# Sample top-k threshold search reworked from one bit per step to two, with fp16 counts and a retuned scheduler priority table

A Trainium2 kernel in Tile, reviewed for correctness before it was run.

## The reference

~~~python
import math
import jax, jax.numpy as jnp
from jax import lax
import numpy as np
D_MODEL = 1024
BATCH = 1
SEQ = 512
DEPTH = 2
DEC_BATCH = 8
DEC_SEQ = 4
PAST_LEN = 2048
PAGE_SIZE = 128
D_MIX = D_MODEL
CHUNK = 128
A_WIDTH = D_MIX // 2
A_GROUPS = 4
A_GW = A_WIDTH // A_GROUPS
B_WIDTH = D_MIX - A_WIDTH
HEAD_DIM = 64
N_HEADS = B_WIDTH // HEAD_DIM
N_KV_HEADS = 2
KV_GROUP = N_HEADS // N_KV_HEADS
IDX_HEADS = 8
IDX_DIM = 32
TOPK_MAX = 256
ROPE_THETA = 10000.0
Q_BLOCK = 128
D_FF = 4 * D_MODEL
D_PLE = 256
ALPHA = (2.0 * DEPTH) ** 0.25
BETA = (8.0 * DEPTH) ** -0.25
LN_EPS = 1e-5
SPLIT_SIZES = (A_WIDTH, A_WIDTH, N_HEADS * HEAD_DIM, N_KV_HEADS * HEAD_DIM,
               N_KV_HEADS * HEAD_DIM, IDX_HEADS * IDX_DIM, IDX_DIM, IDX_HEADS)
D_IN = sum(SPLIT_SIZES)
SPLIT_POINTS = tuple(sum(SPLIT_SIZES[:i + 1]) for i in range(len(SPLIT_SIZES) - 1))
N_PAGES = PAST_LEN // PAGE_SIZE
N_PHYS_PAGES = (5 * DEC_BATCH * N_PAGES) // 4
TOPK_PROMPT = min(TOPK_MAX, SEQ // 4)
TOPK_SAMPLE = min(TOPK_MAX, (PAST_LEN + DEC_SEQ) // 4)
kernel_name = "hymba_gmlp_dsa_deepnorm_decoder_step"
def layer_norm(x, g, b):
    xf = x.astype(jnp.float32)
    mu = jnp.mean(xf, axis=-1, keepdims=True)
    var = jnp.mean(jnp.square(xf - mu), axis=-1, keepdims=True)
    y = (xf - mu) * lax.rsqrt(var + LN_EPS) * g.astype(jnp.float32) + b.astype(jnp.float32)
    return y.astype(x.dtype)
def rope(x, pos):
    d = x.shape[-1]
    half = d // 2
    inv = ROPE_THETA ** (-jnp.arange(half, dtype=jnp.float32) / half)
    ang = pos.astype(jnp.float32)[:, None] * inv[None, :]
    cos = jnp.cos(ang)[None, :, None, :]
    sin = jnp.sin(ang)[None, :, None, :]
    xf = x.astype(jnp.float32)
    x1, x2 = xf[..., :half], xf[..., half:]
    return jnp.concatenate([x1 * cos - x2 * sin, x2 * cos + x1 * sin], axis=-1).astype(x.dtype)
def chunk_mix(u, vn, w_s, b_s):
    B, S = u.shape[:2]
    n = min(CHUNK, S)
    nc = S // n
    mask = jnp.tril(jnp.ones((n, n), dtype=bool))
    w = jnp.where(mask[None], w_s[:, :n, :n], 0)
    vc = vn.reshape(B, nc, n, A_GROUPS, A_GW)
    gate = jnp.einsum('gts,bcsgd->bctgd', w, vc) + b_s[:, :n].T[None, None, :, :, None]
    return u * gate.reshape(B, S, A_WIDTH)
def indexer_scores(qi, wi, ki):
    s = jnp.einsum('bthd,bld->bthl', qi, ki).astype(jnp.float32) * (IDX_DIM ** -0.5)
    w = wi.astype(jnp.float32) * (IDX_HEADS ** -0.5)
    return jnp.einsum('bthl,bth->btl', jax.nn.relu(s), w)
def attend_selected(q, k_sel, v_sel, valid):
    B, T = q.shape[:2]
    qg = q.reshape(B, T, N_KV_HEADS, KV_GROUP, HEAD_DIM)
    s = jnp.einsum('bthgd,btkhd->bthgk', qg, k_sel).astype(jnp.float32) * (HEAD_DIM ** -0.5)
    s = jnp.where(valid[:, :, None, None, :], s, -jnp.inf)
    p = jax.nn.softmax(s, axis=-1)
    o = jnp.einsum('bthgk,btkhd->bthgd', p.astype(v_sel.dtype), v_sel)
    return o.reshape(B, T, N_HEADS * HEAD_DIM)
def gather_rows(x, idx):
    return jax.vmap(lambda xb, ib: xb[ib])(x, idx)
def prompt_sparse_attn(q, k, v, qi, wi, ki):
    B, S = q.shape[:2]
    nb = S // Q_BLOCK
    def to_blocks(a):
        return a.reshape((B, nb, Q_BLOCK) + a.shape[2:]).swapaxes(0, 1)
    key_pos = jnp.arange(S)
    def block(args):
        q_b, qi_b, wi_b, t0 = args
        tpos = t0 + jnp.arange(Q_BLOCK)
        I = indexer_scores(qi_b, wi_b, ki)
        causal = key_pos[None, :] <= tpos[:, None]
        I = jnp.where(causal[None], I, -jnp.inf)
        _, idx = lax.top_k(I, TOPK_PROMPT)
        valid = idx <= tpos[None, :, None]
        return attend_selected(q_b, gather_rows(k, idx), gather_rows(v, idx), valid)
    starts = jnp.arange(nb, dtype=jnp.int32) * Q_BLOCK
    out = lax.map(block, (to_blocks(q), to_blocks(qi), to_blocks(wi), starts))
    return out.swapaxes(0, 1).reshape(B, S, N_HEADS * HEAD_DIM)
def sample_sparse_attn(q, k_new, v_new, qi, wi, ki_new, ck, cv, cki, page_table):
    DB, T = q.shape[:2]
    L = PAST_LEN + T
    ki_past = cki[page_table].reshape(DB, PAST_LEN, IDX_DIM)
    ki_all = jnp.concatenate([ki_past, ki_new], axis=1)
    I = indexer_scores(qi, wi, ki_all)
    tpos = PAST_LEN + jnp.arange(T)
    causal = jnp.arange(L)[None, :] <= tpos[:, None]
    I = jnp.where(causal[None], I, -jnp.inf)
    _, idx = lax.top_k(I, TOPK_SAMPLE)
    valid = idx <= tpos[None, :, None]
    is_past = idx < PAST_LEN
    pidx = jnp.minimum(idx, PAST_LEN - 1)
    page = jnp.take_along_axis(page_table, (pidx // PAGE_SIZE).reshape(DB, -1), axis=1)
    row = page.reshape(idx.shape) * PAGE_SIZE + pidx % PAGE_SIZE
    nidx = jnp.clip(idx - PAST_LEN, 0, T - 1)
    ck_flat = ck.reshape(-1, N_KV_HEADS, HEAD_DIM)
    cv_flat = cv.reshape(-1, N_KV_HEADS, HEAD_DIM)
    sel = is_past[..., None, None]
    k_sel = jnp.where(sel, ck_flat[row], gather_rows(k_new, nidx))
    v_sel = jnp.where(sel, cv_flat[row], gather_rows(v_new, nidx))
    return attend_selected(q, k_sel, v_sel, valid)
def trunk_layer(h, pe, pos, attn_fn, w_in, sgu_ln_g, sgu_ln_b, sgu_w, sgu_b, w_o,
                ln1_g, ln1_b, w_ff1, w_ff2, w_ple_gate, w_ple_proj, ln2_g, ln2_b):
    B, S = h.shape[:2]
    z = h @ w_in
    a_u, a_v, q, k, v, qi, ki, wi = jnp.split(z, SPLIT_POINTS, axis=-1)
    a_u = jax.nn.gelu(a_u, approximate=False)
    a_v = jax.nn.gelu(a_v, approximate=False)
    vn = layer_norm(a_v.reshape(B, S, A_GROUPS, A_GW), sgu_ln_g, sgu_ln_b)
    a_out = chunk_mix(a_u, vn, sgu_w, sgu_b)
    q = rope(q.reshape(B, S, N_HEADS, HEAD_DIM), pos)
    k = rope(k.reshape(B, S, N_KV_HEADS, HEAD_DIM), pos)
    v = v.reshape(B, S, N_KV_HEADS, HEAD_DIM)
    qi = rope(qi.reshape(B, S, IDX_HEADS, IDX_DIM), pos)
    ki = rope(ki[:, :, None, :], pos)[:, :, 0, :]
    b_out = attn_fn(q, k, v, qi, wi, ki)
    mix = jnp.concatenate([a_out, b_out], axis=-1) @ w_o
    h = layer_norm(ALPHA * h + mix, ln1_g, ln1_b)
    ff = jnp.square(jax.nn.relu(h @ w_ff1)) @ w_ff2
    ple = jax.nn.sigmoid(h @ w_ple_gate) * (pe @ w_ple_proj)
    h = layer_norm(ALPHA * h + ff + ple, ln2_g, ln2_b)
    n = min(CHUNK, S)
    chunk_rows = vn.reshape(B, S, A_WIDTH)[:, S - n:]
    return h, k, v, ki, chunk_rows
def setup_inputs(seed: int = 0) -> dict:
    key = jax.random.key(seed)
    ks = jax.random.split(key, 24)
    f32 = jnp.float32
    nrm = lambda k, shp: jax.random.normal(k, shp, dtype=f32)
    col_scale = jnp.concatenate([
        jnp.ones((2 * A_WIDTH + N_HEADS * HEAD_DIM + N_KV_HEADS * HEAD_DIM,), f32),
        jnp.full((N_KV_HEADS * HEAD_DIM,), BETA, f32),
        jnp.ones((IDX_HEADS * IDX_DIM + IDX_DIM + IDX_HEADS,), f32)])
    perm = jax.random.permutation(ks[23], N_PHYS_PAGES)[:DEC_BATCH * N_PAGES]
    return {
        "x_prompt": nrm(ks[0], (BATCH, SEQ, D_MODEL)),
        "x_sample": nrm(ks[1], (DEC_BATCH, DEC_SEQ, D_MODEL)),
        "p_prompt": nrm(ks[2], (DEPTH, BATCH, SEQ, D_PLE)),
        "p_sample": nrm(ks[3], (DEPTH, DEC_BATCH, DEC_SEQ, D_PLE)),
        "cache_k": nrm(ks[4], (DEPTH, N_PHYS_PAGES, PAGE_SIZE, N_KV_HEADS, HEAD_DIM)),
        "cache_v": nrm(ks[5], (DEPTH, N_PHYS_PAGES, PAGE_SIZE, N_KV_HEADS, HEAD_DIM)),
        "cache_kidx": nrm(ks[6], (DEPTH, N_PHYS_PAGES, PAGE_SIZE, IDX_DIM)),
        "page_table": perm.reshape(DEC_BATCH, N_PAGES).astype(jnp.int32),
        "w_in": nrm(ks[7], (DEPTH, D_MODEL, D_IN)) * (D_MODEL ** -0.5) * col_scale,
        "sgu_ln_g": 1.0 + 0.1 * nrm(ks[8], (DEPTH, A_GROUPS, A_GW)),
        "sgu_ln_b": 0.1 * nrm(ks[9], (DEPTH, A_GROUPS, A_GW)),
        "sgu_w": nrm(ks[10], (DEPTH, A_GROUPS, CHUNK, CHUNK)) * (CHUNK ** -0.5),
        "sgu_b": 1.0 + 0.1 * nrm(ks[11], (DEPTH, A_GROUPS, CHUNK)),
        "w_o": nrm(ks[12], (DEPTH, D_MIX, D_MODEL)) * (D_MIX ** -0.5) * BETA,
        "ln1_g": 1.0 + 0.1 * nrm(ks[13], (DEPTH, D_MODEL)),
        "ln1_b": 0.1 * nrm(ks[14], (DEPTH, D_MODEL)),
        "w_ff1": nrm(ks[15], (DEPTH, D_MODEL, D_FF)) * (D_MODEL ** -0.5),
        "w_ff2": nrm(ks[16], (DEPTH, D_FF, D_MODEL)) * (D_FF ** -0.5) * BETA,
        "w_ple_gate": nrm(ks[17], (DEPTH, D_MODEL, D_MODEL)) * (D_MODEL ** -0.5),
        "w_ple_proj": nrm(ks[18], (DEPTH, D_PLE, D_MODEL)) * (D_PLE ** -0.5) * BETA,
        "ln2_g": 1.0 + 0.1 * nrm(ks[19], (DEPTH, D_MODEL)),
        "ln2_b": 0.1 * nrm(ks[20], (DEPTH, D_MODEL)),
    }
def reference(x_prompt, x_sample, p_prompt, p_sample, cache_k, cache_v, cache_kidx, page_table,
              w_in, sgu_ln_g, sgu_ln_b, sgu_w, sgu_b, w_o, ln1_g, ln1_b, w_ff1, w_ff2,
              w_ple_gate, w_ple_proj, ln2_g, ln2_b):
    pos_prompt = jnp.arange(x_prompt.shape[1], dtype=jnp.int32)
    pos_sample = PAST_LEN + jnp.arange(x_sample.shape[1], dtype=jnp.int32)
    hp, hs = x_prompt, x_sample
    kp, vp, kip, cp = [], [], [], []
    ksm, vsm, kism, csm = [], [], [], []
    for i in range(DEPTH):
        lw = (w_in[i], sgu_ln_g[i], sgu_ln_b[i], sgu_w[i], sgu_b[i], w_o[i], ln1_g[i], ln1_b[i],
              w_ff1[i], w_ff2[i], w_ple_gate[i], w_ple_proj[i], ln2_g[i], ln2_b[i])
        hp, k_, v_, ki_, c_ = trunk_layer(hp, p_prompt[i], pos_prompt, prompt_sparse_attn, *lw)
        kp.append(k_); vp.append(v_); kip.append(ki_); cp.append(c_)
        attn_s = (lambda ck, cv, cki: (lambda q, k, v, qi, wi, ki: sample_sparse_attn(
            q, k, v, qi, wi, ki, ck, cv, cki, page_table)))(cache_k[i], cache_v[i], cache_kidx[i])
        hs, k_, v_, ki_, c_ = trunk_layer(hs, p_sample[i], pos_sample, attn_s, *lw)
        ksm.append(k_); vsm.append(v_); kism.append(ki_); csm.append(c_)
    return (hp, hs, jnp.stack(kp), jnp.stack(vp), jnp.stack(kip), jnp.stack(cp),
            jnp.stack(ksm), jnp.stack(vsm), jnp.stack(kism), jnp.stack(csm))
_drawn_inputs = setup_inputs
def setup_inputs(seed=0):
    import zlib
    import numpy as np
    out = dict(_drawn_inputs(seed))
    spreads = {}
    factors = {}
    for name, (base, spread) in spreads.items():
        noise = np.random.default_rng([zlib.crc32(name.encode()), seed]).standard_normal(out[name].shape)
        drawn = base * np.exp(spread * noise) if base else spread * noise
        out[name] = __import__('jax').numpy.asarray(drawn.astype(out[name].dtype))
    for name, factor in factors.items():
        out[name] = (out[name] * factor).astype(out[name].dtype)
    return out
~~~

## The kernel before

This version passed the check below.

Parts that the change does not touch are left out, as marked.

~~~python
import numpy as np
import concourse.bacc as bacc
import concourse.bass as bass
import concourse.tile as tile
from concourse import mybir
from concourse.bass_utils import run_bass_kernel_spmd
F32 = mybir.dt.float32
F32R = mybir.dt.float32r
BF16 = mybir.dt.bfloat16
F16 = mybir.dt.float16
I32 = mybir.dt.int32
AF = mybir.ActivationFunctionType
ALU = mybir.AluOpType
AX = mybir.AxisListType
PSUM = bass.MemoryType.PSUM
DRAM = bass.MemoryType.DRAM
D = 1024
SEQ = 512
L = 2
NB = 8
T = 4
PAST = 2048
PAGE = 128
NQ = PAST + T
NPG = PAST // PAGE
NPHYS = 160
SB = NB * T
NT = SB + SEQ
H0 = 272
HALF = ((0, H0), (H0, NT))
LNCH = (((0, 92), (92, 92), (180, 92)), ((272, 92), (364, 92), (452, 92)))
BH = ((0,), (0,), (0, 1), (1,), (1,))
KTOP = 128
STOP = 256
ALPHA = (2.0 * L) ** 0.25
EPS = 1e-5
NEG = -1e30
MARGIN = 500.0
NE = 8
RU = 4
UR = 8
UN = 3
KP = 2
CUT = (288,)
NH = NT // 2
ST = 3
RING = 5
F2 = (((0, 1), (0, 1)),) + tuple(((c,), (h,)) for c in range(2, 8) for h in range(2))
F2L = F2[:7] + tuple(((c,), (h,)) for h in range(2) for c in (5, 6, 7))
F2E = F2[:5] + tuple(((c,), (h,)) for h in range(2) for c in (4, 5, 6, 7))
STEPS = ((0, 5), (5, 9), (9, 13), (13, 16))
WARM = 9
GL = 1200.0
WP = 0.928
WO = 10.5
PR = {'q_sample': 13.5, 'free_raw': 8.0, 'gmix': 7.5, 'evac_c1': 14.0, 's_scores': 17.0, 's_block': 17.5, 'mix_b': 4.5, 'load_r': 6.5, 'kidx': 7.5, 's_attn': 5.0, 'evac_au': -2.5, 'head': 1.5, 's_kt': 6.0, 'loads': 7.5, 'evac_q': -4.0, 'sgu_load': 13.5, 's_relu': 1.0, 'mix_a': 14.5, 'setup1': 8.5, 's_attn_f': 10.5, 'gmlp': 4.5, 'unit': 9.0, 'load_pe': 13.0, 'evac_oa': -0.5, 'backbone': -5.5, 'evac_c0': -3.5, 'setup2': -2.0, 'splits': -2.5, 's_qk': 3.5, 'gnorm': 3.0, 'store': 3.0, 'setup': 13.0, 'wout22': 11.5, 'wadd': 12.0, 'mtee': 4.0, 'fin': 0.5, 'wsum': 7.0, 'wcopy': 0.5, 'evac_p': 10.0, 'ln1': 2.0, 'moving': 11.5, 'vload': 2.5, 'split_x': -1.0, 'evac_f2': 0.0, 'warm': 7.5, 'wsplit': 6.0, 'mv': 5.0, 'evac_o': 9.5, 'wout': 11.5, 'ln2': 10.5, 'evac_g': 0.0}
TBS = (3, 1, 2, 0)
BIAS = 65.107
GBIAS = 422.464
DMARGIN = 1200.0
XMARGIN = 800.0
BLK = [(0, SB)] + [(SB + 128 * i, 128) for i in range(4)]
C1W = 288
C0W = 264
class Ev:
    def __init__(self):
        self.t = None
        self.e = None
class Al:
    def __init__(self, tag, shape, dt=F32):
        self.tag, self.shape, self.dt = tag, shape, dt
class Alt:
    def __init__(self, *opts):
        self.opts = opts
class Stream:
    def __init__(self, gen, prio, t):
        self.gen, self.prio, self.ready, self.item, self.e = gen, prio, t, None, None
class Sched:
    def __init__(self, pools, caps):
        self.pools = pools
        self.cap = {t: [0.0] * n for t, n in caps.items()}
        self.tag = {}
        self.eng = {}
        self.streams = []
        self.cur = None
        self.n = 0
        self.mode = 0
        self.port = {"V": [], "G": []}
    def start(self, o, t):
        if len(o) > 2 and o[0] in self.port:
            for a, b in sorted(self.port["G" if o[0] == "V" else "V"]):
                if a < t + o[1] and t < b:
                    t = b
        return t
    def spawn(self, gen, prio=0):
        s = Stream(gen, PR.get(gen.__name__, prio), self.cur.ready if self.cur else 0.0)
        s.e = self.cur.e if self.cur else None
        self.streams.append(s)
# ... lines 99 to 114 left out
    def run(self):
        while self.streams:
            moved = True
            while moved:
                moved = False
                for s in list(self.streams):
# ... lines 121 to 129 left out
                    elif isinstance(it, Al):
                        av = self.cap[it.tag]
                        if av:
# ... lines 133 to 137 left out
                            t = object() if it.shape is None else self.pools[it.tag].tile(
# ... lines 139 to 143 left out
            for s in self.streams:
                if isinstance(s.item, (list, Alt)):
                    opts = s.item.opts if isinstance(s.item, Alt) else (s.item,)
                    bo = None
                    for i, o in enumerate(opts):
                        e, c = o[0][:2]
                        st = self.start(o[0], max(s.ready + hop(s.e, e), self.eng.get(e, 0.0)))
# ... lines 151 to 163 left out
            for o in (s.item.opts[ch] if isinstance(s.item, Alt) else s.item):
# ... lines 165 to 167 left out
                if e == "P" and mode(o) != self.mode:
                    self.mode = mode(o)
                    t += SWITCH
                if len(o) > 2 and e in self.port:
                    self.port[e] = self.port[e][-24:] + [(t0, t + PORT)]
                self.eng[e] = t
# ... lines 174 to 176 left out
SWITCH = 95.0
PORT = 60.0
def mode(o):
    return o[2] if len(o) > 2 else 0
HOP = {"VV": 127.0, "AA": 132.0, "GG": 104.0, "VA": 128.0, "VG": 203.0, "VP": 376.0, "AV": 131.0, "AG": 159.0,
       "AP": 366.0, "GV": 76.0, "GA": 77.0, "GP": 320.0, "PV": 196.0, "PA": 197.0, "PG": 270.0, "QD": 650.0, "GD": 650.0}
# ... lines 183 to 210 left out
def const_pack():
# ... lines 212 to 224 left out
    for bi in range(5):
        pos = PAST + np.arange(128) % T if bi == 0 else (bi - 1) * 128 + np.arange(128)
        o = 0
        for half in (32, 16):
            inv = (10000.0 ** (-np.arange(half, dtype=np.float32) / np.float32(half)).astype(np.float64)).astype(np.float32)
            ang = (pos.astype(np.float32)[:, None] * inv[None]).astype(np.float32).astype(np.float64)
            c, s = np.cos(ang).astype(np.float32), np.sin(ang).astype(np.float32)
            n = len(pos)
            tabs[:n, bi, o:o + 2 * half] = np.concatenate([c, c], 1)
            tabs[:n, bi, o + 2 * half:o + 4 * half] = np.concatenate([-s, s], 1)
# ... lines 235 to 257 left out
    add("ssum", np.tile(np.eye(SB), (4, 1)))
# ... lines 259 to 264 left out
    nm = np.zeros((128, 1))
    gall = np.zeros((128, 128))
    gneg = np.zeros((128, 128))
    sel = np.zeros((128, 2, 4, 128))
    for (b, t4, t), r in row.items():
        if t4 > t:
            nm[r] = -3e38
        for u4 in range(4):
            gall[r, row[b, u4, t]] = 1
            gneg[r, row[b, u4, t]] = (1 if t4 < u4 else 0) - 1
        for kv in range(2):
# ... lines 276 to 281 left out
    add("e4", e)
    tab = np.zeros((128, L, 16))
    for l in range(L):
        tab[:, l] = NPHYS * 16 * l + np.arange(16)
    add("tk", tab)
    tv = np.zeros((128, L, 2))
    for l in range(L):
# ... lines 289 to 294 left out
    off = 0
    add("gall", gall)
    add("gneg", gneg)
    add("sel", sel)
    return main, np.concatenate(parts, 1), cols
def layout(inp):
# ... lines 301 to 339 left out
    ln = np.stack([inp["ln1_g"], inp["ln1_b"], inp["ln2_g"], inp["ln2_b"]], 1)
    a["ln"] = ln.reshape(L, 4, 8, 128).transpose(3, 0, 1, 2).reshape(128, L * 32)
    a["ck"] = inp["cache_k"].reshape(L * NPHYS * 16, 1024)
    a["cv"] = inp["cache_v"].reshape(L * NPHYS * 16, 1024)
    a["cki"] = inp["cache_kidx"].reshape(L * NPHYS * 4, 1024)
    pt = inp["page_table"]
    a["pt"] = np.concatenate([pt.reshape(128, 1), np.tile(pt.T, (8, 1))], 1)
    return {k: np.ascontiguousarray(v) for k, v in a.items()}
def build(tc, I, O, cols):
    nc = tc.nc
    V, A, G, PE, SP = nc.vector, nc.scalar, nc.gpsimd, nc.tensor, nc.sync
    from contextlib import ExitStack
    ctx = ExitStack()
    caps = {"Ah": 1, "Al": 1, "Bh": 1, "Bl": 1, "w": 5, "raw": 4, "hi": 4, "lo": 4, "u": 23, "t": 11, "mm": 2, "at": 6}
    sb = ctx.enter_context(tc.tile_pool(name="sb", bufs=1))
    pools = {t: ctx.enter_context(tc.tile_pool(name="p_" + t, bufs=n, **({"space": PSUM} if t in ("mm", "at") else {})))
             for t, n in caps.items()}
    dr = ctx.enter_context(tc.tile_pool(name="dr", bufs=1, space=DRAM))
    S = Sched(pools, dict(caps, lk=1, un=UN, st=ST))
    U = [128, NT]
    def pair(i):
        return ("Ah", "Al") if i % 2 == 0 else ("Bh", "Bl")
    def const(name, shape, dt=F32):
        return sb.tile(list(shape), dt, tag=name, name=name)
    ncol = cols["_main"][1]
    cp = const("cp", [128, ncol])
    def cc(name):
        o, n = cols[name]
        return cp[:, o:o + n]
    ones = const("ones", [128, 128])
    V.memset(ones, 1.0)
    ident = const("ident", [128, 128])
    G.memset(ident, 0.0)
    G.affine_select(ident, ident, pattern=[[-1, 128]], compare_op=ALU.not_equal, fill=1.0, base=0, channel_multiplier=1)
    rope_t = cc("rope").rearrange("p (b c) -> p b c", b=5)
    cmask = cc("cmask")
    identR = const("identR", [128, 128], F32R)
    V.tensor_copy(identR, ident)
    gall = const("gall", [128, 128], F16)
    gallf = const("gallf", [128, 128])
    gneg = const("gneg", [128, 128], F16)
    sel = const("sel", [128, 2, 4, 128], BF16)
    zero = const("zero", [128, 1])
    V.memset(zero, 0.0)
    e4 = const("e4", [128, 2], F32R)
    lnp = const("lnp", [128, L, 4, 8])
    QB = const("QB", [128, NB, 2, T, 4])
    V.memset(QB.rearrange("p a b c d -> p (a b c d)"), 0.0)
    hD = dr.tile([D, NT], F32, tag="hD", name="hD")
    idxK = const("idxK", [128, L, 16], I32)
    idxI = const("idxI", [128, L, 4], I32)
    idxV = const("idxV", [128, L, 2, NB], I32)
    pti = const("pti", [128, 1 + NB], I32)
    ptf = const("ptf", [128, 1])
    def back(e, lat=900.0):
        t = S.cur.ready + lat
        S.cur.ready, S.cur.e = S.eng[e], None
        return t
    def at(ev, t):
        S.set(ev)
        ev.t, ev.e = t, None
    refs = {}
    pte, cpe, ste = Ev(), Ev(), Ev()
    def drop(t):
        if refs.get(id(t), 0):
            refs[id(t)] -= 1
        else:
            S.free(t)
    def put(t, *ios, ev=None):
        refs[id(t)] = refs.get(id(t), 0) + 1
        S.spawn(store(t, ios, ev), 0)
    def store(t, ios, ev):
        for o, i in ios:
            yield cQ(64)
            SP.dma_start(o, i)
            r = back("Q", 1500.0)
        S.cur.ready = r
        drop(t)
        if ev is not None:
            S.set(ev)
    def warm():
        ps = yield Al("at", [128, 512])
        for _ in range(WARM):
            yield [("P", 215.0)]
            mm(ps[:, :128], ones, ones, True, True)
        S.free(ps)
    def setup():
        yield cQ(8)
        SP.dma_start(pti, I["pt"])
        S.cur.ready += 900.0
        yield [("V", 700.0)]
        V.tensor_copy(ptf, pti[:, 0:1])
        for l in range(L):
            for u in range(4):
                V.tensor_scalar(idxI[:, l, u:u + 1], ptf, 4.0, float(NPHYS * 4 * l + u), op0=ALU.mult, op1=ALU.add)
        S.set(pte)
    def setup1():
        yield cQ(ncol)
        SP.dma_start(cp, I["cmain"])
        yield cQ(64)
        SP.dma_start(lnp.rearrange("p a b c -> p (a b c)"), I["ln"])
        S.cur.ready += 900.0
        S.set(cpe)
        yield pte
        p16 = const("p16", [128, 1])
        pvf = const("pvf", [128, NB])
        yield [("V", 700.0)]
        V.tensor_copy(e4, cc("e4"))
        V.tensor_scalar(p16, ptf, 16.0, None, op0=ALU.mult)
        V.tensor_scalar(idxK.rearrange("p a b -> p (a b)"), cc("tk"), p16, None, op0=ALU.add)
        V.tensor_copy(pvf, pti[:, 1:])
        V.tensor_scalar(pvf, pvf, 16.0, None, op0=ALU.mult)
        tv = cc("tv").rearrange("p (a b) -> p a b", a=L)
        for l in range(L):
            for h2 in range(2):
                V.tensor_scalar(idxV[:, l, h2, :], pvf, tv[:, l, h2:h2 + 1], None, op0=ALU.add)
        S.set(ste)
    def setup2():
        st = yield Al("w", [128, 2 * NT])
        yield cQ(768)
        SP.dma_start(st[:, :768], I["cbf"][:, :768])
        S.cur.ready += 900.0
        yield [("G", 3000.0)]
        G.tensor_copy(gall, st[:, 0:128])
        G.tensor_copy(gallf, st[:, 0:128])
        G.tensor_copy(gneg, st[:, 128:256])
        sv = sel.rearrange("p a b c -> p (a b c)")
        G.tensor_copy(sv[:, 0:512], st[:, 256:768])
        S.free(st)
        st = yield Al("w", [128, 2 * NT])
        yield cQ(512)
        SP.dma_start(st[:, :512], I["cbf"][:, 768:1280])
        S.cur.ready += 900.0
        yield [("G", 2000.0)]
        G.tensor_copy(sv[:, 512:1024], st[:, :512])
        S.free(st)
    def gather(out, src, idx):
        G.indirect_dma_start(out=out, out_offset=None, in_=src,
                             in_offset=bass.IndirectOffsetOnAxis(ap=idx, axis=0))
    class Chunk:
        pass
    chunks = []
    splitq = []
    PACKS = (("A11", "A12"), ("S2", "S1"), ("S3", "S4"), ("A22",))
    WB = ("A11", "S2", "S1", "A12", "S3", "S4", "A22")
    def chunk(src, f, g=False, native=False, s=False, cut=()):
        c = Chunk()
        c.src, c.f, c.g, c.native = src, f, g, native
        c.parts = [(a, b, Ev(), Ev()) for a, b in zip((0,) + cut, cut + (f,))]
        c.loaded, c.ready = c.parts[-1][2:]
        c.sdone = Ev() if s else None
        chunks.append(c)
        if not native:
            splitq.append(c)
        return c
    class Wino:
        pass
    def wchunk(src0, src1, queue=True):
        c = Wino()
        c.raws = (chunk(src0, 1024, native=True), chunk(src1, 1024, native=True))
        c.ev = {b: Ev() for b in WB}
        c.hl = {}
        c.left = [4, 3]
        if queue:
            splitq.append((c, PACKS))
        return c
    W = []
    for l in range(L):
# ... lines 508 to 518 left out
        w["f1"], w["f2"] = [None] * 16, [[None] * 4 for _ in range(8)]
        for q, (p0, p1) in enumerate(STEPS):
            for p in range(p0, p1):
                w["f1"][p] = wchunk(I["w_f1"][l, 2 * p, 0], I["w_f1"][l, 2 * p + 1, 0])
            for c in range(8):
                w["f2"][c][q] = chunk(I["w_f2"][l, c, q], 1024)
        W.append(w)
    def loads():
        xb = yield Al("Bh", [128, 8, NT])
        left = [8]
        x0 = I["x0"].rearrange("p (k n) -> p k n", k=8)
        order = []
        for a, b, c in ((0, 1, 0), (1, 3, None), (3, 4, 1), (4, 6, None), (6, 7, 2), (7, 8, None)):
            order.append((a, b))
            if c is not None:
                order += [(chunks[c], q) for q in range(len(chunks[c].parts))][:1 if c == 0 else None]
            if a == 1:
                order[-1:-1] = [(chunks[0], q) for q in range(1, len(chunks[0].parts))]
        order += [setup, setup1] + [(c, 0) for c in chunks[3:]]
        for c in order:
            if not isinstance(c, tuple):
                S.spawn(c(), 9)
                if c is setup:
                    S.spawn(kidx(LY[0]), 5)
                continue
            c, q = c
            if isinstance(c, int):
# ... lines 546 to 549 left out
                for k in range(c, q):
                    S.spawn(split_x(k, xb, left), 9 - 0.5 * k)
                S.cur.ready = r
                continue
# ... lines 554 to 564 left out
    def wsum(c, free):
# ... lines 566 to 570 left out
        for name, x, z, op, done_with in (("S1", a21, a22, ALU.add, ()), ("S2", "S1", a11, ALU.subtract, (0,)),
# ... lines 572 to 574 left out
            E = G if (yield Alt([cD(512)], [cG(512)])) else V
# ... lines 576 to 590 left out
    def wsplit(c, names, src, hi, lo, ready):
        n = 512 * len(names)
        yield ready
        x = src()
        yield [cS(n)]
        A.copy(hi[:, :n], x)
        E = G if (yield Alt([cD(n)], [cG(n)])) else V
# ... lines 598 to 606 left out
    def splits():
        for c in splitq:
            if isinstance(c, tuple):
                c, packs = c
                if packs[0][0] == "A11":
                    c.sums = {f"S{i}": Ev() for i in range(1, 5)}
                    S.spawn(wsum(c, c.sums), 9)
                yield c.raws[0].loaded
                for pack in packs:
                    hi = yield Al("hi", [128, 1024], F32R)
                    lo = yield Al("lo", [128, 1024], F32R)
                    slot = [hi, lo, len(pack)]
                    for j, name in enumerate(pack):
                        o = 512 * j
                        c.hl[name] = (hi[:, o:o + 512], lo[:, o:o + 512], slot)
                    if pack[0][0] == "S":
                        for j, name in enumerate(pack):
                            S.spawn(wsplit(c, (name,), lambda c=c, name=name: c.S[name][0][:, :512], c.hl[name][0], c.hl[name][1],
                                           c.sums[name]), 8)
                    elif pack[0] == "A11":
                        S.spawn(wsplit(c, pack, lambda c=c: c.raws[0].raw, hi, lo, c.raws[0].loaded), 8)
                    else:
                        S.spawn(wsplit(c, pack, lambda c=c: c.raws[1].raw[:, 512:], hi, lo, c.raws[1].loaded), 8)
                continue
            for i, (a, b, le, re) in enumerate(c.parts):
# ... lines 632 to 638 left out
                E = G if c.g and (yield Alt([cD(b - a)], [cG(b - a)])) else V
# ... lines 640 to 648 left out
    def wprod(c, name, ps, mov, start, stop):
# ... lines 650 to 659 left out
        if slot[2] == 0:
            S.free(slot[0])
            S.free(slot[1])
    def wcopy(T, name, ps, ev):
        T[name] = yield Al("t", [128, 288])
        yield from copy(T[name][:, :NH], ps[:, :NH], NH)
        S.set(ev)
    def wadd(T, name, ps, need, ev):
        yield need
        T[name] = yield Al("t", [128, 288])
        yield [cV(NH)]
        V.tensor_tensor(T[name][:, :NH], T["s1"][:, :NH], ps[:, :NH], op=ALU.add)
        S.set(ev)
    def wout(T, name, ps, fin, ci, th):
        t = T[name]
        yield [cV(NH)]
# ... lines 676 to 678 left out
    def wout22(T, fin, need):
# ... lines 680 to 682 left out
        E = G if (yield Alt([cD(NH)], [cG(NH)])) else V
# ... lines 684 to 686 left out
    def wino1(c, M):
# ... lines 688 to 691 left out
        S.spawn(wcopy(c.T, "s1", c.pa, c.e[1]), 11)
    def wino2(c, M, fin):
        yield c.e[1]
        yield from wprod(c, "A12", c.pa, M["B21"], False, True)
        S.spawn(fin(0, 0, None, c.pa), 10)
    def wino3(c, M, fin, early):
        T, (_, e1, e2, e3, e4) = c.T, c.e
        pb = yield Al("at", [128, 512])
# ... lines 700 to 715 left out
        S.spawn(wout(T, "s1", pb, fin, 1, 0), 10)
    def wino(c, M, fin):
        yield from wino1(c, M)
        yield from wino3(c, M, fin, False)
# ... lines 720 to 741 left out
    X = {}
# ... lines 743 to 770 left out
    small = {}
    def sm(name, shape, dt=F32):
        if name not in small:
            small[name] = const(name, shape, dt)
        return small[name]
    def ln_acc(c, half, r, st):
# ... lines 777 to 791 left out
        E = G if (yield Alt([cD(n)], [cG(n)])) else V
# ... lines 793 to 840 left out
    def ln_col(l, which, half, r, pa, pb, c, xi, dst, cnt):
# ... lines 842 to 858 left out
        if xi is not None:
            yield [cS(n)]
            A.copy(xh[:, c, a:b], t[:, :n])
            E = G if (yield Alt([cD(n)], [cG(n)])) else V
# ... lines 863 to 868 left out
        S.set(lnd[l][which // 2][half][c])
    def split_x(c, xb, left):
        if c == 0:
            xh = yield Al("Ah", [128, 8, NT], F32R)
# ... lines 873 to 890 left out
    def rope(n, bi, dst, ps, nh, hd, t, E=None, paid=True):
        cst = cG if E is not None else cV
        E = E or V
# ... lines 894 to 908 left out
        E = G if (yield Alt([cD(w)], [cG(w)])) else V
# ... lines 910 to 929 left out
    LY = [new_layer(l) for l in range(L)]
    def kidx(y):
        l = y.l
        y.kiT = yield Al(pair(l + 1)[1], [128, NB * NPG * 32])
        kv = y.kiT.rearrange("p (bp t) -> p t bp", t=32)
        raws = []
        yield pte
        def pre(u):
            raw = yield Al("w", [128, 2 * NT])
            yield cI()
# ... lines 940 to 958 left out
        S.set(y.kiT_ready)
    def evac_c1(y, bi, ps):
        l, (o, n) = y.l, BLK[bi]
        yield cpe
# ... lines 963 to 1024 left out
    def evac_c0(y, bi, ps):
        l, (o, n) = y.l, BLK[bi]
        t = yield Al("t", [128, 288])
        qr = yield Al("t", [128, 288])
        wi = sm(f"wi{bi}", [128, 8])
        yield [cC(8)]
        A.copy(wi, ps[:, 256:264])
# ... lines 1032 to 1034 left out
        if bi == 0:
# ... lines 1036 to 1051 left out
            V.tensor_tensor(am[:32, :128].rearrange("p (a t h) -> p (a t) h", a=4, t=T),
                            cc("am")[:32].rearrange("p (a h) -> p a h", h=8),
                            p[:32, None, 256:264].to_broadcast([32, 16, 8]), op=ALU.mult)
            S.free(p)
            p = yield Al("at", [128, 512])
# ... lines 1057 to 1060 left out
            wv = y.Wt.rearrange("p (f b c) -> p f b c", f=2, b=4)
            mv = cc("mwt").rearrange("p (f c) -> p f c", f=2)
            for f in range(2):
                V.tensor_tensor(wv[:, f], p[:, 4 * f:4 * f + 4, None].to_broadcast([128, 4, 32]),
                                mv[:, f, None, :].to_broadcast([128, 4, 32]), op=ALU.mult)
            S.free(p)
            S.set(y.q4)
            S.spawn(s_scores(y), 3)
        else:
            lk = yield Al("lk", None)
# ... lines 1071 to 1092 left out
            N = bi * 128
            work = yield Al("u", U)
            for h in range(8):
# ... lines 1096 to 1099 left out
                yield [cA(N)]
                A.activation(r[:, :N], p[:, :N], AF.Relu, scale=1.0 / 16.0)
                S.free(p)
                yield [cX(N)]
# ... lines 1104 to 1113 left out
            G.affine_select(work[:, N - 128:N], work[:, N - 128:N], pattern=[[-1, 128]], compare_op=ALU.is_ge,
                            fill=-3e38, base=0, channel_multiplier=1)
            m8 = sm(f"m8{bi}", [128, 8])
            for _ in range(KTOP // 8):
                yield [cV(N)]
# ... lines 1119 to 1122 left out
            yield [cW(N)]
            V.tensor_scalar(mk[:, :N], work[:, :N], -3.2e38, NEG, op0=ALU.is_gt, op1=ALU.mult)
            S.free(work)
            y.work[bi - 1] = mk
            S.set(y.mask[bi - 1])
    def s_relu(p, R, ev, b4):
        r = yield Al("u", U)
        yield [cA(512)]
        A.activation(r[:, :512], p, AF.Relu, scale=1.0 / 16.0)
        S.free(p)
        R[b4] = r
        S.set(ev[b4])
    def s_scores(y):
# ... lines 1136 to 1139 left out
        pn = yield Al("at", [128, 512])
        yield [("P", 1700.0)]
        for b in range(NB):
            mm(pn[:, b:b + 1], q4[:, b, :], y.kin[:, b:b + 1], True, True)
        rn = sm("rn", [128, NB])
        yield [cA(8)]
        A.activation(rn, pn[:, :NB], AF.Relu, scale=1.0 / 16.0)
        yield [("P", 300.0, 32)]
        for b in range(NB):
            q = 32 * (b % 4)
            mm(pn[q:q + 32, 16:17], wt[:, b, :], rn[:, b:b + 1], b < 4, b >= 4)
        y.I = yield Al("u", U)
        yield [cD(1)]
        V.scalar_tensor_tensor(y.I[:, 512:513], pn[:, 16:17], 2.0 ** 40, cc("nm"), op0=ALU.mult, op1=ALU.add)
        S.free(pn)
        pi = yield Al("at", [128, 512])
        for f in range(2):
            R, ev = [None] * 4, [Ev() for _ in range(4)]
            for b4 in range(4):
                p = yield Al("at", [128, 512])
                b = 4 * f + b4
                yield [cP4(512)]
                mm(p, q4[:, b, :], y.kiT[:, b * 512:(b + 1) * 512], True, True)
                S.spawn(s_relu(p, R, ev, b4), 5)
            for e in ev:
                yield e
            yield [("P", 900.0, 32)]
            for b4 in range(4):
                mm(pi[32 * b4:32 * b4 + 32, :], wt[:, 4 * f + b4, :], R[b4][:, :512], f == 0, f == 1)
            for r in R:
                S.free(r)
        S.free(y.Q4)
        S.free(y.kiT)
        S.set(y.mix_al)
        yield [cV(512)]
        V.tensor_scalar(y.I[:, :512], pi, 2.0 ** 40, 0.0, op0=ALU.mult, op1=ALU.add)
        S.free(pi)
        Iv = y.I[:, :513]
        cnt = sm("cnt", [128, 1], F16)
        cf = sm("cf", [128, 1])
        c = sm("c", [128, 1], I32)
        d = sm("d", [128, 1], I32)
        c2 = sm("c2", [128, 1])
        c3 = sm("c3", [128, 1])
        ps = yield Al("at", [128, 512])
        dp = ps[:, 8:9].bitcast(I32)
        lim = NQ - 2 * STOP + 0.5
        def count(thr):
            yield [("A", 707.0)]
            A.activation(y.maskb, Iv, AF.Sign, scale=-1.0, bias=thr, accum_out=cf)
            S.cur.ready += MARGIN
            yield [("P", 140.0)]
            mm(ps[:, 0:1], gallf, cf, True, True)
            S.cur.ready += 100.0
        yield from count(zero)
        yield [("V", 270.0)]
        V.tensor_scalar(d, ps[:, 0:1], lim, -float(2 ** 31), op0=ALU.is_gt, op1=ALU.mult)
        V.tensor_scalar(c, d, 31, 2 ** 30, op0=ALU.arith_shift_right, op1=ALU.bitwise_xor)
        for bit in range(30, -1, -1):
            yield from count(c.bitcast(F32))
            yield [("V", 70.0)]
            V.tensor_scalar(dp, ps[:, 0:1], lim, float(2 ** bit), op0=ALU.is_gt, op1=ALU.mult)
            yield [("V", 70.0)]
            V.scalar_tensor_tensor(c, dp, (2 ** (bit - 1)) if bit else 0, c, op0=ALU.bitwise_xor, op1=ALU.bitwise_xor)
        thr = c.bitcast(F32)
        yield [("V", 665.0)]
        V.tensor_scalar(y.maskb, Iv, thr, None, op0=ALU.is_gt, op1=ALU.add, accum_out=cnt)
        yield [("P", 5.0)]
        mm(ps[:, 0:1], gall, cnt, True, True)
        yield from vs(
            (V.tensor_scalar, c2, thr, 1.0 - 2.0 ** -24, None, dict(op0=ALU.mult)),
            (V.scalar_tensor_tensor, c3, thr, 0.75 * 2.0 ** -23, thr, dict(op0=ALU.mult, op1=ALU.add)),
            (V.tensor_tensor, c2, c2, c3, dict(op=ALU.max)),
            (V.tensor_tensor, c2, c2, thr, dict(op=ALU.subtract)),
            (V.scalar_tensor_tensor, c2, ps[:, 0:1], STOP - 0.5, c2, dict(op0=ALU.is_gt, op1=ALU.mult)),
            (V.tensor_tensor, c2, c2, thr, dict(op=ALU.add)),
            (V.tensor_scalar, c3, c2, -1.0, None, dict(op0=ALU.mult)),
            (V.tensor_tensor, c3, c3, c2, dict(op=ALU.max)),
            (V.scalar_tensor_tensor, c3, c3, 2.0 ** -88, c2, dict(op0=ALU.is_ge, op1=ALU.mult)))
        thr = c3
        E = yield Al("t", [128, 576], F16)
        Gt = yield Al("t", [128, 576], F16)
        yield [("V", 400.0)]
        V.tensor_scalar(E[:, :513], Iv, thr, None, op0=ALU.is_equal)
        yield [("V", 700.0)]
        V.tensor_scalar(Gt[:, :513], Iv, thr, None, op0=ALU.is_gt, op1=ALU.add, accum_out=cnt)
        S.free(y.I)
        pa = yield Al("at", [128, 512])
        pb = yield Al("at", [128, 512])
        yield [("P", 700.0)]
        mm(ps[:, 0:1], gall, cnt, True, True)
        mm(pa, gall, E[:, :512], True, True)
        mm(ps[:, 1:2], gall, E[:, 512:513], True, True)
        mm(pb, gneg, E[:, :512], True, True)
        mm(ps[:, 2:3], gneg, E[:, 512:513], True, True)
        rem = sm("rem", [128, 1])
        rk = yield Al("u", U)
        yield [("V", 200.0)]
        V.tensor_scalar(rem, ps[:, 0:1], -1.0, float(STOP), op0=ALU.mult, op1=ALU.add)
        yield [cV(1024)]
        V.tensor_tensor_scan(rk[:, :512], ones[:, 0:1].to_broadcast([128, 512]), pa, 0.0, op0=ALU.mult, op1=ALU.add)
        V.tensor_tensor(rk[:, 512:513], rk[:, 511:512], ps[:, 1:2], op=ALU.add)
        S.free(pa)
# ... lines 1243 to 1253 left out
        src = rk[:, :512].rearrange("p (g h o t) -> p h t o g", h=2, o=8, t=2)
        dst = y.maskb[:, :512].rearrange("p (h t o g) -> p h t o g", h=2, o=8, t=2)
        for h in range(2):
            yield [cX(256)]
            V.tensor_scalar(dst[:, h], src[:, h], -NEG, NEG, op0=ALU.mult, op1=ALU.add)
        yield [("V", 70.0, 1)]
        V.tensor_scalar(y.maskb[:, 512:513], rk[:, 512:513], -NEG, NEG, op0=ALU.mult, op1=ALU.add)
        S.free(rk)
        S.set(y.smask)
    def q_sample(y):
        ps = yield Al("at", [128, 512])
        for h in range(2):
# ... lines 1266 to 1293 left out
        S.set(y.qr[0])
    def evac_q(y, h, bi, ps):
        o, n = BLK[bi]
        qr = yield Al("t", [128, 288])
# ... lines 1298 to 1323 left out
        S.set(y.qe[bi][h])
    def sgu_load(y):
        l = y.l
        y.sg = yield Al("u", U)
# ... lines 1328 to 1330 left out
        yield cQ(512)
        SP.dma_start(y.sg[:, :512], I["sgug"][l, 0:1, :].to_broadcast([128, 512]))
        yield cQ(512)
        SP.dma_start(y.sb[:, :512], I["sgug"][l, 1:2, :].to_broadcast([128, 512]))
        yield cQ(512)
        SP.dma_start(y.wT[:, :512], I["sguT"][l])
# ... lines 1337 to 1339 left out
        for h in range(2):
            SP.dma_start(br[64 * h:64 * h + 64, :256], I["sgub"][l, :, 256 * h:256 * h + 256].to_broadcast([64, 256]))
        for h in range(2):
            for i in range(2):
                yield [("G", 200.0)]
                G.memset(sm(f"gs{h}{i}", [128, 6]), 0.0)
                G.memset(sm(f"gq{h}{i}", [128, 6]), 1.0)
        S.set(y.gz)
        yield [("G", 1000.0)]
# ... lines 1349 to 1359 left out
        S.set(y.bz)
    def gmlp(y, h, bi, ps):
        o, n = BLK[bi]
        av = yield Al("t", [128, 288])
        bs = 0 if bi < 3 else 1
        c = 2 * (bi if bi < 3 else bi - 3)
        sa = sm(f"gs{h}{bs}", [128, 6])
        sq = sm(f"gq{h}{bs}", [128, 6])
        if bi == 0:
            yield from copy(av[:, :256], ps[:, :256], 256)
# ... lines 1370 to 1374 left out
        for g in range(2):
            yield [cA(128, 1)]
            A.activation(av[:n, g * 128:g * 128 + 128], ps[:n, g * 128:g * 128 + 128], AF.Gelu,
                         accum_out=sa[:n, c + g:c + g + 1])
        S.free(ps)
        jk = yield Al("t", [128, 288])
        for g in range(2):
            yield [cS(128, 1)]
            A.activation(jk[:n, :128], av[:n, g * 128:g * 128 + 128], AF.Square, accum_out=sq[:n, c + g:c + g + 1])
        S.free(jk)
        S.set(y.sums[h, bi])
        gelu_done(y)
        y.avt[h, bi] = av
    def gnorm(y, h, bs):
        for bi in bs:
            yield y.sums[h, bi]
# ... lines 1391 to 1403 left out
    def gmix(y, h, bi, yy, nb):
# ... lines 1405 to 1411 left out
        E = G if (yield Alt([cD(256)], [cG(256)])) else V
        E.tensor_tensor(av[:n, :256], av[:n, :256], y.sg[:n, hs], op=ALU.mult)
        E = G if (yield Alt([cD(256)], [cG(256)])) else V
# ... lines 1415 to 1444 left out
    def mix_a(y, g):
# ... lines 1446 to 1448 left out
        E = G if (yield Alt([cD(NT)], [cG(NT)])) else V
# ... lines 1450 to 1456 left out
    def head(y, tb, kv, p, P, res):
        N = (tb + 1) * 128
# ... lines 1459 to 1483 left out
    def unit(y, tb, j):
# ... lines 1485 to 1493 left out
        N = (tb + 1) * 128
# ... lines 1495 to 1497 left out
        for kv in range(2):
            P = yield Al("u", U)
# ... lines 1500 to 1541 left out
    def s_qk(y):
# ... lines 1543 to 1547 left out
        kraw = []
        def pre(u):
            t = yield Al("w", [128, 2 * NT])
            yield cI()
# ... lines 1552 to 1558 left out
        for u in range(16):
            raw, tr = kraw.pop(0)
            S.cur.ready = max(S.cur.ready, tr)
            KT = yield Al("w", [128, 8, 128])
# ... lines 1563 to 1569 left out
            if u + 3 < 16:
                yield from pre(u + 3)
    def s_kt(y, u, g, p, KT):
        yield from copy(KT[:, 4 * g:4 * g + 4, :], p, 512)
        S.free(p)
# ... lines 1575 to 1598 left out
        if u == 15:
            S.set(y.S_done)
    def s_attn(y):
        l = y.l
        yield y.mix_al
        Vb = yield Al(pair(l + 1)[1], [128, 4, 2 * NT])
        vg = {}
        tv = {}
        def vload(g):
            f, h2 = divmod(g, 2)
            for b4 in range(4):
# ... lines 1610 to 1681 left out
        S.set(y.mixb[0])
    def s_attn_f(y, f, Pn, mx, nm, su, rs, vg, ob, fin):
        for h2 in range(2):
            for qd in range(2):
# ... lines 1686 to 1745 left out
        S.set(fin[f])
    def load_r(y, cs):
        for c in cs:
            if c >= RU:
# ... lines 1750 to 1757 left out
            at(y.rl[c], back("Q"))
    def evac_oa(y, c, half, ps):
        a, b = HALF[half]
        n = b - a
# ... lines 1762 to 1766 left out
        S.set(y.oa[c][half])
    def evac_o(y, c, half, ps, st):
        a, b = HALF[half]
        n = b - a
# ... lines 1771 to 1776 left out
        S.set(y.oacc[c][half])
    def ln1(y, half, st):
        for c in range(8):
            yield y.oacc[c][half]
# ... lines 1781 to 1789 left out
    def sub(n, out, x, z):
        E = G if (yield Alt([cD(n)], [cG(n)])) else V
        E.tensor_tensor(out, x, z, op=ALU.subtract)
    def moving(y):
        M = y.M
# ... lines 1795 to 1808 left out
        for nm in ("T4", "T2", "T3"):
# ... lines 1810 to 1827 left out
            if nm == "T4":
                S.set(y.xal["B12"])
    def mv(y, nm, i, need, src, after):
        yield need
        if nm in y.xal:
# ... lines 1833 to 1841 left out
        S.set(m[2])
    def mtee(y, i):
        h0, h1 = lnd[y.l][0]
        for e in (h0[i], h1[i], h0[i + 4], h1[i + 4]):
# ... lines 1846 to 1866 left out
    def r_used(y, c):
        y.gcnt[c] += 1
        if y.gcnt[c] == 5:
            S.free(y.R[c])
    def evac_g(y, c, th, ps):
        sl = slice(th * NH, th * NH + NH)
        t = yield Al("t", [128, 288])
# ... lines 1874 to 1888 left out
    def fin_f1(y, p):
        def fin(ci, th, t, ps):
            k = 2 * p + ci
            sl = slice(th * NH, th * NH + NH)
# ... lines 1893 to 1915 left out
        return fin
    def evac_f2(y, q, c, half, ps, st):
        a, b = HALF[half]
        n = b - a
# ... lines 1920 to 1926 left out
        if q == 3:
            yield from ln_acc(c, half, r, st)
            S.set(y.gacc[c][half])
    def evac_p(y, c, half, ps):
        a, b = HALF[half]
        n = b - a
# ... lines 1933 to 1939 left out
        S.set(y.proj[c][half])
    def ln2(y, half, st):
        last = y.l == L - 1
        for c in range(8):
# ... lines 1944 to 1950 left out
        if y.ln2c == 2:
# ... lines 1952 to 1954 left out
            S.free(st["s2"])
    def load_pe(y):
        yield y.vwe
        h = yield Al("w", [128, 2, NT], F32R)
# ... lines 1959 to 1970 left out
        S.set(y.pready)
    def s_block(y, cs, wd, fn, *args):
        ps = yield Al("at", [128, 512])
        k = 0
# ... lines 1975 to 1987 left out
        S.spawn(fn(y, *args, 0, ps), 4)
    def free_raw(c):
        yield c.sdone
        S.free(c.raw)
    def backbone():
        for y in LY:
            l, w = y.l, W[y.l]
# ... lines 1995 to 2232 left out
            else:
                pw = yield Al("mm", [128, 512])
                yield from fill(pw, 10, None)
    def evac_au(y, g, half, ps):
        a, b = HALF[half]
        yield [cA(b - a)]
# ... lines 2239 to 2255 left out
def kernel(**inputs):
# ... lines 2257 to 2262 left out
    I = {k: nc.dram_tensor("in_" + k, a.shape, mybir.dt.from_np(a.dtype), kind="ExternalInput").ap()
         for k, a in arrays.items()}
    outs = {"y": (D, NT), "k": (L, NT, 128), "v": (L, NT, 128), "ki": (L, NT, 32), "cv": (L, SB + 128, 512)}
    O = {k: nc.dram_tensor("out_" + k, s, F32, kind="ExternalOutput").ap() for k, s in outs.items()}
# ... lines 2267 to 2285 left out
~~~

## The change

The sampling path finds its 256th-largest indexer score by searching over the bit pattern of an fp32 threshold. The new version settles two bits per step by counting against three candidate thresholds at once, so 15 radix-4 steps and one last single-bit step replace 31 serial round trips across ScalarE, TensorE and VectorE. Counts are stored as fp16, which is exact for sums of 513 signs, so the fp32 copy of the group matrix can go. The candidate digits come from a small int32 table kept in the search's own PSUM bank, and the stream priorities are retuned for the shorter chain.

~~~diff
--- before.py
+++ after.py
@@ -52,9 +52,9 @@
 WARM = 9
 GL = 1200.0
 WP = 0.928
 WO = 10.5
-PR = {'q_sample': 13.5, 'free_raw': 8.0, 'gmix': 7.5, 'evac_c1': 14.0, 's_scores': 17.0, 's_block': 17.5, 'mix_b': 4.5, 'load_r': 6.5, 'kidx': 7.5, 's_attn': 5.0, 'evac_au': -2.5, 'head': 1.5, 's_kt': 6.0, 'loads': 7.5, 'evac_q': -4.0, 'sgu_load': 13.5, 's_relu': 1.0, 'mix_a': 14.5, 'setup1': 8.5, 's_attn_f': 10.5, 'gmlp': 4.5, 'unit': 9.0, 'load_pe': 13.0, 'evac_oa': -0.5, 'backbone': -5.5, 'evac_c0': -3.5, 'setup2': -2.0, 'splits': -2.5, 's_qk': 3.5, 'gnorm': 3.0, 'store': 3.0, 'setup': 13.0, 'wout22': 11.5, 'wadd': 12.0, 'mtee': 4.0, 'fin': 0.5, 'wsum': 7.0, 'wcopy': 0.5, 'evac_p': 10.0, 'ln1': 2.0, 'moving': 11.5, 'vload': 2.5, 'split_x': -1.0, 'evac_f2': 0.0, 'warm': 7.5, 'wsplit': 6.0, 'mv': 5.0, 'evac_o': 9.5, 'wout': 11.5, 'ln2': 10.5, 'evac_g': 0.0}
+PR = {'q_sample': 13.5, 'free_raw': 8.0, 'gmix': 7.5, 'evac_c1': 14.5, 's_scores': 18.0, 's_block': 17.5, 'mix_b': 2.5, 'load_r': 9.0, 'kidx': 8.0, 's_attn': 3.0, 'evac_au': 9.5, 'head': 1.5, 's_kt': 6.0, 'loads': 8.5, 'evac_q': -4.0, 'sgu_load': 9.0, 's_relu': 2.0, 'mix_a': 14.5, 'setup1': 4.5, 's_attn_f': 11.0, 'gmlp': 7.5, 'unit': 8.0, 'load_pe': -1.5, 'evac_oa': 0.0, 'backbone': -5.5, 'evac_c0': -3.5, 'setup2': -3.0, 'splits': -2.5, 's_qk': 2.0, 'gnorm': 6.0, 'store': 3.0, 'setup': 9.0, 'wout22': 11.5, 'wadd': 12.0, 'mtee': 4.0, 'fin': -2.0, 'wsum': 0.0, 'wcopy': 2.0, 'evac_p': 10.0, 'ln1': 2.5, 'moving': 9.5, 'vload': 3.5, 'split_x': -1.0, 'evac_f2': 9.0, 'warm': 13.0, 'wsplit': 6.5, 'mv': 5.0, 'evac_o': 9.5, 'wout': 12.0, 'ln2': 6.5, 'evac_g': 0.0}
 TBS = (3, 1, 2, 0)
 BIAS = 65.107
 GBIAS = 422.464
 DMARGIN = 1200.0
@@ -375,9 +375,8 @@
     cmask = cc("cmask")
     identR = const("identR", [128, 128], F32R)
     V.tensor_copy(identR, ident)
     gall = const("gall", [128, 128], F16)
-    gallf = const("gallf", [128, 128])
     gneg = const("gneg", [128, 128], F16)
     sel = const("sel", [128, 2, 4, 128], BF16)
     zero = const("zero", [128, 1])
     V.memset(zero, 0.0)
@@ -460,9 +459,8 @@
         SP.dma_start(st[:, :768], I["cbf"][:, :768])
         S.cur.ready += 900.0
         yield [("G", 3000.0)]
         G.tensor_copy(gall, st[:, 0:128])
-        G.tensor_copy(gallf, st[:, 0:128])
         G.tensor_copy(gneg, st[:, 128:256])
         sv = sel.rearrange("p a b c -> p (a b c)")
         G.tensor_copy(sv[:, 0:512], st[:, 256:768])
         S.free(st)
@@ -1175,33 +1173,53 @@
         V.tensor_scalar(y.I[:, :512], pi, 2.0 ** 40, 0.0, op0=ALU.mult, op1=ALU.add)
         S.free(pi)
         Iv = y.I[:, :513]
         cnt = sm("cnt", [128, 1], F16)
-        cf = sm("cf", [128, 1])
-        c = sm("c", [128, 1], I32)
-        d = sm("d", [128, 1], I32)
+        cf = sm("cf", [128, 3], F16)
+        c = sm("c", [128, 3], I32)
         c2 = sm("c2", [128, 1])
         c3 = sm("c3", [128, 1])
         ps = yield Al("at", [128, 512])
-        dp = ps[:, 8:9].bitcast(I32)
+        di = ps[:, 8:9].bitcast(I32)
+        pre = sm("pre", [128, 3], I32)
+        tab = ps[:, 16:64].bitcast(I32).rearrange("p (k j) -> p k j", j=3)
+        yield [("V", 70.0 * 19)]
+        for j in range(3):
+            V.memset(tab[:, 0, j:j + 1], (j + 1) * 2 ** 29)
+        for i in range(1, 15):
+            V.tensor_scalar(tab[:, i, :], tab[:, i - 1, :], 0.25, None, op0=ALU.mult)
+        V.memset(tab[:, 15, :], 1)
+        V.tensor_copy(pre, tab[:, 0, :])
         lim = NQ - 2 * STOP + 0.5
-        def count(thr):
-            yield [("A", 707.0)]
-            A.activation(y.maskb, Iv, AF.Sign, scale=-1.0, bias=thr, accum_out=cf)
+        def count(*thr):
+            for j, t in enumerate(thr):
+                yield [("A", 707.0)]
+                with nc.allow_low_precision(reason="sums of 513 signs are exact"):
+                    A.activation(y.maskb, Iv, AF.Sign, scale=-1.0, bias=t, accum_out=cf[:, j:j + 1])
             S.cur.ready += MARGIN
             yield [("P", 140.0)]
-            mm(ps[:, 0:1], gallf, cf, True, True)
+            mm(ps[:, :len(thr)], gall, cf[:, :len(thr)], True, True)
             S.cur.ready += 100.0
         yield from count(zero)
         yield [("V", 270.0)]
-        V.tensor_scalar(d, ps[:, 0:1], lim, -float(2 ** 31), op0=ALU.is_gt, op1=ALU.mult)
-        V.tensor_scalar(c, d, 31, 2 ** 30, op0=ALU.arith_shift_right, op1=ALU.bitwise_xor)
-        for bit in range(30, -1, -1):
-            yield from count(c.bitcast(F32))
+        V.tensor_scalar(di, ps[:, 0:1], lim, -float(2 ** 31), op0=ALU.is_gt, op1=ALU.mult)
+        V.scalar_tensor_tensor(c, di.to_broadcast([128, 3]), 31, pre, op0=ALU.arith_shift_right, op1=ALU.bitwise_xor)
+        for i in range(15):
+            k = 29 - 2 * i
             yield [("V", 70.0)]
-            V.tensor_scalar(dp, ps[:, 0:1], lim, float(2 ** bit), op0=ALU.is_gt, op1=ALU.mult)
+            V.scalar_tensor_tensor(pre, tab[:, i + 1, :], 2 << k, c[:, 0:1].to_broadcast([128, 3]), op0=ALU.bitwise_xor, op1=ALU.bitwise_xor)
+            yield from count(*(c[:, j:j + 1].bitcast(F32) for j in range(3)))
             yield [("V", 70.0)]
-            V.scalar_tensor_tensor(c, dp, (2 ** (bit - 1)) if bit else 0, c, op0=ALU.bitwise_xor, op1=ALU.bitwise_xor)
+            V.tensor_scalar(ps[:, 4:7], ps[:, 0:3], lim, None, op0=ALU.is_gt, op1=ALU.add, accum_out=c2)
+            yield [("V", 70.0)]
+            V.tensor_scalar(di, c2, float(2 ** k), None, op0=ALU.mult)
+            yield [("V", 70.0)]
+            V.tensor_tensor(c, di.to_broadcast([128, 3]), pre, op=ALU.bitwise_xor)
+        c = c[:, 0:1]
+        yield from count(c.bitcast(F32))
+        yield [("V", 140.0)]
+        V.tensor_scalar(di, ps[:, 0:1], lim, None, op0=ALU.is_gt)
+        V.tensor_tensor(c, di, c, op=ALU.bitwise_xor)
         thr = c.bitcast(F32)
         yield [("V", 665.0)]
         V.tensor_scalar(y.maskb, Iv, thr, None, op0=ALU.is_gt, op1=ALU.add, accum_out=cnt)
         yield [("P", 5.0)]
~~~

## The check

The check is the build for the chip, then a run in the instruction-level simulator with its race detector on. The run must end, and the outputs must be finite and agree with the reference within bounds. The ways it can end:

A. it passes
B. a data race: two accesses to the same memory (SBUF, PSUM or DRAM) that nothing orders, a PSUM bank conflict among them
C. a semaphore race: a wait that different increments can meet, or an increment or clear that is not ordered with a wait and can change what the wait sees
D. deadlock or hang: instructions wait on each other for ever, whether the build finds the cycle, the simulator stops, or the run times out
E. NaN or inf turns up in an output or on the way
F. wrong values: finite, but they differ from the reference by more than the check allows
G. a read of memory that was never written or still holds another tile's data, or an access out of bounds
H. the build refuses the kernel: no space, an operand or instruction that the hardware rules do not allow, or a check of the builder such as low-precision accumulation
I. the chip stops the program with an error

## The review, before the run

**Search algebra.** Let B be the key with the undecided bits clear, complemented when the threshold is negative. Entering step i, `c[:, j]` is B ^ (j+1)·2^k with k = 29−2i. The number n of "too high" candidates is monotone, so the digit is 3−n, which equals 3^n on two bits. The next base is therefore c0 ^ (2<<k) ^ n·2^k. `pre` holds `tab[:, i + 1, :]` ^ (2<<k) ^ c0, and `V.tensor_tensor(c, di…, pre, op=ALU.bitwise_xor)` adds n·2^k.

Steps k = 29…1 settle bits 30…1. `tab[:, 15, :]` = 1 then proposes bit 0, and the final `is_gt` and xor clear it when it is too high. All 31 bits are covered.

**Table values.** Row 0 is (1,2,3)·2^29. Fourteen multiplications by 0.25 end at (2,4,6). Every entry has at most two significant bits, so the int32→fp32→int32 trips are exact. n·2^k is at most 3·2^29 and fits int32. Each of the 48 words is written before it is read.

**Sign step.** `di` is 0 or −2^31. The arithmetic shift by 31 gives 0 or −1, which leaves or complements `pre`, as the old code did.

**NaN candidates.** The first keys are 2^-63, 2 and 2^65 (negative side: about −2^65, −2, −2^-63). Scores are scaled by 2^40, so the search does not enter the NaN exponent range. The −3e38 mask entry plus such a threshold stays finite.

**fp16 counts.** Sums lie in [−513, 513] and fp16 holds integers exactly to 2048. The matmul adds four of them in fp32. `gall` already multiplied an fp16 `cnt`. The accumulator write is wrapped in `nc.allow_low_precision`, with the `yield` outside the `with`. The first count reads only `cf[:, :1]`, so no unwritten column is consumed.

**PSUM bank of `ps`.** The table must survive 15 matmuls with start set in its own bank. The Trainium skill's PSUM page says such a matmul clears written bits over the bank, not data. The unchanged code relies on the same thing: `rem` reads `ps[:, 0:1]` after later starts on columns 1 and 2. Columns 0–2, 4–6, 8 and 16–63 do not overlap.

**VectorE against TensorE on that bank.** The read of `tab` for `pre` is not ordered before the next matmul by data flow through `c`. Both accesses are on the tile `ps`, though, and same-bank pairs on one tile are serialised by the framework. `c` is rewritten only after the matmul that consumed all three activations, and its reuse as a bias is a tracked dependency. `y.maskb` is scratch in all three activations.

**Operand rules.** Each new VectorE instruction takes at most one PSUM tensor: `tab` with `c`, or `di` with `pre`. PSUM outputs are 4-byte. Bitwise operands are all int32. `c2` is fp32, so the accumulator is not read into an integer.

**Slots and space.** `ps` was already held through the search and the number of "at" tiles is unchanged. Removing `gallf` frees 512 bytes per partition, and the new constants are a few bytes each.

**Least trusted place.** The `PR` changes reorder emission across the whole kernel. `gall`, `gneg` and `sel` are filled by `setup2`, which sets no visible event, so their write-before-read order rests on modelled time. The first count comes only after `q4`, the gathered index keys and the score matmuls, far later than two short loads. `gall` is also the first copy in `setup2`, so the new use is no earlier than that of `gallf`. Slots are handed out only when free in emission order, so a reorder should not deadlock.

Smaller doubts are `arith_shift_right` inside `scalar_tensor_tensor` and an fp16 `accum_out` on ScalarE. Both have close precedents in the old code (the shift in `tensor_scalar`, fp16 `cnt` on VectorE).

Chances: A 0.82, B 0.03, C 0.01, D 0.03, E 0.01, F 0.04, G 0.02, H 0.03, I 0.01.

Forecast: A

## The result

The version passed the check. It also gave the right result on a Trainium2 chip.

## Which parts matter

Each of these was run through the same check:

- the change without its part at lines 56 to 56 (from `PR = {'q_sample': 13.5, 'free_raw': 8.0, 'gmix': 7.5, 'evac_c1': 14.0,`) of the kernel before: passed the check

## Why

The threshold search is the risky part, and it holds because each step ends with exactly the bits the old search would have chosen.

**The digit update.** Entering a step with k = 29 − 2i, column j of `c` is the base with (j+1)·2^k flipped. `pre` turns column 0's digit from 1 into 3 and adds the next row, through `tab[:, i + 1, :], 2 << k, c[:, 0:1]`. After `V.tensor_tensor(c, di.to_broadcast([128, 3]), pre, op=ALU.bitwise_xor)` the digit is 3 ^ n, where n is the number of candidates found too high.

If n = 0 the digit is 3, and if n = 3 it is 0. Without the `2 << k` term, n = 0 would have left digit 1, a finite but wrong threshold.

**The last bit.** Row 14 of the table is (2, 4, 6). A further multiplication by 0.25 would give (0.5, 1, 1.5), so `V.memset(tab[:, 15, :], 1)` writes the last row. The closing `is_gt` and xor then drop that bit if it is too high. The 15 steps settle bits 30 to 1, and this settles bit 0.

**The same predicate.** `lim` and the `AF.Sign` count are unchanged, so with a monotone count both searches arrive at one threshold.

A candidate with an infinite or NaN pattern would need a positive threshold of about 2^125 or a negative one near the bottom of fp32. With scores scaled by 2^40, that is far outside the normal inputs. Only a handful of masked keys per query hold −3e38.

**fp16 counts.** Each `cf` entry lies in −513 to 513, and fp16 holds every integer to 2048. The four rows are added by the matmul in fp32, where 2052 is exact. Summing the four rows in fp16 first could have rounded odd totals above 2048.

**The table inside the search bank.** `tab` fills columns 16 to 63 of `ps`. The counts use 0 to 2, the comparison 4 to 6, and `di` uses 8. Seventeen matmuls from `count`, with both flags true, hit that bank after the table is written, fifteen of them before its last row is read.

The Trainium skill's PSUM page says that a first matmul clears only the written bits of its bank and leaves the data. The kernel before relied on the same thing when `rem` read `ps[:, 0:1]` after later matmuls on columns 1 and 2. Table entries placed on columns 0 to 2 would have been overwritten.

**VectorE against TensorE.** The read of `tab` for `pre` does not feed the following matmul, so data flow alone does not order them. Both touch one tile in one bank, and the framework serialises such pairs. Hand-placed semaphores following only the `c` → `cf` chain would have left this read open to a bank collision.

**Operand rules.** Every new VectorE instruction takes at most one tensor from PSUM. Its PSUM outputs are 4-byte types. `accum_out=c2` is fp32, and its power-of-two product is then written to the int32 `di`.

**Priorities.** The version without the new `PR` line also passed, so the rewritten search does not need the retuned table. The full version passed with it, so the new emission order neither deadlocks nor reads `gall` before `setup2` fills it.

**Not settled.** The new `PR` table with the old search was not run. Neither was the fp16 accumulator without `nc.allow_low_precision`, so whether that guard is needed is open. No timing is shown, so the speed gain is not established. No run shows what margin separates the `gall` copy from its first use.

## On a chip

The simulator's race detector counts PSUM bank conflicts, but a pass still rests on the simulator's model of two things: whether a table in PSUM survives matmuls that restart the bank, and whether two engines collide on that bank. The Trainium skill's PSUM page supports the first and names the second as a hardware error. Here the chip run also gave the right result, which speaks for this build and input but says nothing of other inputs.

## The review in hindsight

The forecast of A was right. Two steps decided it: the derivation that "the digit is 3−n, which equals 3^n on two bits", and the check that the PSUM table outlives the matmuls, tied to the older read of `rem`.

Two closings were thinner than they look. "Scores are scaled by 2^40, so the search does not enter the NaN exponent range" gives a conclusion without the bound. The missing step is that every earlier digit must be at its extreme, which needs a threshold near the limits of fp32.

"Slots are handed out only when free in emission order, so a reorder should not deadlock" is a general argument rather than a trace of the holders. The pass supports the result, not that argument.

Naming the `PR` table as the least trusted place was reasonable, since it can shift when any stream is emitted. The run without it shows that the search change does not need it.

## What to carry to other kernels

When a bitwise search goes from one bit per step to several, write out what each candidate column holds on entry and exit, and follow the last table row and the leftover bit separately. When a working table moves into a PSUM bank that matmuls restart, list the columns of every user, and check that a restart clears only written bits and that reads outside the data chain are still ordered per bank. When counts are narrowed to fp16, bound each stored value against 2048 and check where the wider sum is formed.
